# A change to a kernel

A Trainium2 kernel in Tile for eight cores. Each change is traced through the code before it is run; then its result is given, and at the end why.

## The inputs

From the reference program:

~~~python
D_MODEL = 1024
BATCH = 1
SEQ = 512
DEPTH = 1
GRID_W = 64
CTX_LEN = 256
D_A = D_MODEL
HEAD_A = 64
H_A = D_A // HEAD_A
R_W = 64
R_A = 64
R_G = 128
SHIFT_W = 3
GN_EPS = 64e-5
D_B = D_MODEL
CHUNK = 128
G_B = 8
C_B = D_B // G_B
N_EXP = 16
CAP_FACTOR = 2
D_FF = 2 * D_MODEL
N_RWKV = 3 * D_A + 2 * R_W + 2 * R_A + R_G
N_IN = N_RWKV + 2 * D_B + 2 * D_MODEL
ALPHA = (2 * DEPTH) ** 0.25
BETA = (8 * DEPTH) ** -0.25
LN_EPS = 1e-5
kernel_name = "hybrid_rwkv7_gmlp_ecmoe_diffusion_block"
_first_inputs = setup_float32
_narrow_inputs = setup_float32
~~~

The reference program's inputs, by name, type and shape, before any split over the cores:

~~~text
x: bfloat16 [1, 512, 1024]
c: bfloat16 [1, 1024]
ctx: bfloat16 [1, 256, 1024]
c_ctx: bfloat16 [1024]
ada_w: bfloat16 [1, 1024, 6144]
ada_b: bfloat16 [1, 6144]
w_in: bfloat16 [1, 1024, 7552]
shift_conv: bfloat16 [1, 3, 3456]
w0: bfloat16 [1, 2, 1024]
w2: bfloat16 [1, 2, 64, 1024]
a0: bfloat16 [1, 2, 1024]
a2: bfloat16 [1, 2, 64, 1024]
g2: bfloat16 [1, 128, 1024]
k_k: bfloat16 [1, 1024]
k_a: bfloat16 [1, 1024]
r_k: bfloat16 [1, 16, 64]
lnx_g: bfloat16 [1, 1024]
lnx_b: bfloat16 [1, 1024]
sgu_ln_g: bfloat16 [1, 1024]
sgu_ln_b: bfloat16 [1, 1024]
sgu_w: bfloat16 [1, 8, 128, 128]
sgu_b: bfloat16 [1, 8, 128]
w_branch_a: bfloat16 [1, 1024, 1024]
w_branch_b: bfloat16 [1, 1024, 1024]
w_out: bfloat16 [1, 1024, 1024]
ln1_g: bfloat16 [1, 1024]
ln1_b: bfloat16 [1, 1024]
router_w: bfloat16 [1, 1024, 16]
exp_w1: bfloat16 [1, 16, 1024, 2048]
exp_w3: bfloat16 [1, 16, 1024, 2048]
exp_w2: bfloat16 [1, 16, 2048, 1024]
ln2_g: bfloat16 [1, 1024]
ln2_b: bfloat16 [1, 1024]
~~~

## The kernel

This version passes the check below. Parts that the changes do not touch are left out, as marked.

~~~python
import math
import ml_dtypes
import numpy as np
import concourse.bass as bass
import concourse.tile as tile
from concourse import mybir
BF = mybir.dt.bfloat16
F32 = mybir.dt.float32
AF = mybir.ActivationFunctionType
OP = mybir.AluOpType
AX = mybir.AxisListType
ALL8 = ("core_a", "core_b", "hbm")
GROUPS = [list(range(8))]
C0 = math.exp(-0.5)
ALPHA = 2.0 ** 0.25
LN_EPS = 1e-5
GN_EPS = 64e-5
# ... lines 18 to 75 left out
def kernel(tc, ins, outs):
    nc = tc.nc
    V, S, G, T = nc.vector, nc.scalar, nc.gpsimd, nc.tensor
    tb, tl, tf = _tables()
    tb_d = nc.inline_tensor(tb, name="tabb")
    tl_d = nc.inline_tensor(tl, name="tabl")
    tf_d = nc.inline_tensor(tf, name="tabf")
# ... lines 83 to 89 stand in the diff
        def ps(shape, dt=F32):
            return psp.tile(shape, dt, tag="b", name="psb")
        cb = pers.tile([128, tb.shape[1]], BF, name="cb")
        cf = pers.tile([128, 448], F32, name="cf")
        ident = cb[:, 0:128]
        bdm = cb[:, 128:256]
# ... lines 96 to 100 left out
        hones = cb[:, 1664:1666]
        identf = cf[:, 0:128]
        iota64 = cf[:, 128:192]
        rowsel = [cf[0:2, 192:320], cf[0:2, 320:448]]
# ... lines 105 to 107 left out
        def evict(dst, src):
            flip[0] ^= 1
            if flip[0]:
                S.copy(dst, src)
            else:
# ... lines 113 to 118 stand in the diff
            nc.sync.dma_start(out=crow[8:16, :], in_=ins["c_ctx"].rearrange("(k p) -> k p", p=128))
# ... lines 120 to 133 stand in the diff
            G.dma_start(out=cf[:], in_=tf_d[:])
            win_d = ins["w_in"][0].rearrange("(k p) c -> p k c", p=128)
            win = early.tile([128, 8, 768], BF, name="win")
            win2 = early.tile([128, 8, 512], BF, name="win2")
            nc.sync.dma_start(out=win[:, :, 384:768], in_=win_d[:, :, 3072:3456])
# ... lines 139 to 157 left out
            T.transpose(pc[:], crs[:], ident[0:16, 0:16])
            cs = st.tile([128, 2, 8], BF, name="cs")
            V.tensor_copy(cs[:].rearrange("p m k -> p (m k)"), pc[:])
            pm0 = ps([2, 512])
            pm1 = ps([2, 256])
# ... lines 163 to 173 stand in the diff
            modf = modall[:].rearrange("p r f -> p (r f)")
            shc = ins["shift_conv"][0]
# ... lines 176 to 179 left out
            for slot, base in ((1, 1024), (2, 2048), (0, 0)):
                di = nc.sync.dma_start(out=win[:, :, 128 * slot:128 * slot + 128],
# ... lines 182 to 197 left out
            g2s = st.tile([128, 128], BF, name="g2s")
            nc.sync.dma_start(out=g2s[:], in_=ins["g2"][0])
            sguw = st.tile([128, 128], BF, name="sguw")
            nc.sync.dma_start(out=sguw[:], in_=ins["sgu_w"][0, 0])
            bvec = st.tile([128, 4, 128], BF, name="bvec")
# ... lines 203 to 221 stand in the diff
            V.tensor_copy(col[:], prow[:])
            omka = st.tile([128, 1], F32, name="omka")
            V.tensor_scalar(omka[:], col[:, 23:24], -1.0, 1.0, OP.mult, OP.add)
# ... lines 225 to 241 stand in the diff
            kS = st.tile([128, 768], BF, name="kS")
            vS = st.tile([128, 768], BF, name="vS")
            rS = st.tile([128, 512], BF, name="rS")
# ... lines 245 to 288 stand in the diff
                    pw = ps([128, hi - lo])
                    T.matmul(pw[:], w2s[64 * d:64 * d + 64, :], dwT[64 * d:64 * d + 64, lo:hi], start=True, stop=True)
                    S.activation(sgt[:, lo:hi], pw[:], AF.Sigmoid, bias=col[:, 18 + d:19 + d])
                    pa = ps([128, hi - lo])
                    T.matmul(pa[:], a2s[64 * d:64 * d + 64, :], daT[64 * d:64 * d + 64, lo:hi], start=True, stop=True)
# ... lines 294 to 316 stand in the diff
            V.tensor_tensor(vsq[:], vmv[:, :, 0], vmv[:, :, 0], OP.mult)
            V.tensor_tensor(vstat[:, :, 1], vmv[:, :, 1], vsq[:], OP.add)
            V.tensor_copy(vstat[:, :, 0], vmv[:, :, 0])
            pvs = ps([8, 128])
            T.transpose(pvs[:], vstat[:].rearrange("p a b -> p (a b)"), identf)
            vsT = st.tile([8, 128], F32, name="vsT")
            V.tensor_copy(vsT[:], pvs[:])
            vsall = st.tile([8, 8, 128], F32, name="vsall")
# ... lines 325 to 436 stand in the diff
            XT = rw.tile([128, 2, 2, 6, 64], BF, name="XT")
            XX = rw.tile([128, 2, 2, 6, 64], BF, name="XX")
            GT = rw.tile([128, 2, 2, 6, 64], BF, name="GT")
            bc6 = lambda m: m.unsqueeze(1).to_broadcast([128, 6, 64])
# ... lines 441 to 471 left out
            for lv in range(5):
# ... lines 473 to 479 left out
                for d in range(2):
                    for h in range(2):
# ... lines 482 to 486 left out
                        S.copy(XT[:, d, h, :, :], px_[:])
                        if lv < 4:
                            py_ = ps([128, 6, 64])
                            T.matmul(py_[:], ident, XX[:, d, h, :, :], start=True, stop=False, skip_group_check=True)
                            for i in range(6):
# ... lines 492 to 497 stand in the diff
                            pA = ps([128, 4, 128])
                            for i in range(n):
                                for h in range(2):
                                    for q in HP:
                                        T.matmul(pA[q, i, 64 * h:64 * h + 64], AT[d][q, h, i0 + i, 2, :],
                                                 vtok[q, i0 + i, 64 * h:64 * h + 64], start=True, stop=True)
                            S.copy(Z[d][:, i0:i0 + n, 128:256], pA[:, 0:n, :])
            for d in range(2):
                for i2 in range(3):
                    pz = ps([128, 2, 2, 128])
# ... lines 508 to 544 left out
            pY = []
            for h in range(2):
                py = ps([128, 4, 64])
                pY.append(py)
                for i in range(4):
                    for d in range(2):
                        for c in range(2):
                            q = HP[c]
# ... lines 553 to 558 stand in the diff
            for s in range(11):
                for d in range(2):
                    ch = order[d][s]
                    i, c = ch // 2, ch % 2
                    dst = STx[:, d, order[d][s + 1], :]
                    if s == 0:
                        V.tensor_copy(dst, NP[:, d, c, i, :])
                    else:
# ... lines 567 to 570 left out
                        V.scalar_tensor_tensor(dst, pS[:], PC[:, d, ch:ch + 1], NP[:, d, c, i, :], OP.mult, OP.add)
                    prev[d] = dst
            for h in range(2):
                hs = HP[h]
                for d in range(2):
                    for ch in order[d][4:]:
# ... lines 577 to 645 stand in the diff
        h2 = late.tile([64, 1024], BF, name="h2")
        lnv = late.tile([64, 4, 1024], BF, name="lnv")
        for j, n in enumerate(("ln1_g", "ln1_b", "ln2_g", "ln2_b")):
            S.dma_start(out=lnv[:, j, :], in_=ins[n].broadcast_to([64, 1024]))
        rwt = late.tile([128, 8, 16], BF, name="rwt")
# ... lines 651 to 659 stand in the diff
            rs_ = pool.tile([64, 1], F32, name=f"lrs{tag}")
            for hh in range(2):
                V.bn_stats(stt_[:, hh, :], src[:, 512 * hh:512 * hh + 512])
            V.bn_aggr(mv_[:], stt_[:].rearrange("p a b -> p (a b)"))
            V.tensor_scalar(rs_[:], mv_[:, 1:2], LN_EPS, None, OP.add)
            rsqrt(rs_[:], rs_[:], 1, 64)
            V.tensor_scalar(src, src, mv_[:, 0:1], rs_[:], OP.subtract, OP.mult)
            V.tensor_tensor(src, src, gi, OP.mult)
            V.tensor_tensor(out_, src, bi, OP.add)
        with tc.tile_pool(name="mix", bufs=1) as mx:
# ... lines 670 to 705 stand in the diff
            V.tensor_copy(h2f[:], x1[:])
            V.tensor_scalar(mb[:, 2, :], mb[:, 2, :], 1.0, None, OP.add)
            ln_rows(mx, h2f[:], h2[:], mb[:, 2, :], mb[:, 1, :], "b")
            pT = ps([128, 8, 64], BF)
# ... lines 710 to 730 left out
            with tc.collective(replica_groups=GROUPS, shared_outs=[afx[:], h2all[:]], sems=2) as cc:
                i0 = cc.remote_dma_broadcast_einops(
                    h2all[:], h2[:],
                    remote_sem=cc.sems[0], repeat="R (i p) c -> S (R p) i c", sizes={"p": 16})
                i1 = cc.remote_dma_broadcast_einops(afx[:], afT[:], remote_sem=cc.sems[1], rearrange="R (S e) (i p) -> S e (i R p)", sizes={"p": 16})
                cc.wait_inc(cc.sems[0], i0, acquire=[h2all[:]])
                cc.wait_inc(cc.sems[1], i1, acquire=[afx[:]])
        with tc.tile_pool(name="moe", bufs=1) as me:
# ... lines 739 to 781 left out
            for f in range(4):
                p1 = ps([128, 512])
                p3 = ps([128, 512])
                for wi, pp in ((0, p1), (1, p3)):
                    for k in range(8):
                        for e in range(2):
                            T.matmul(pp[64 * e:64 * e + 64, :], xeT[:, k, 64 * e:64 * e + 64], wtile[4 * f + 2 * wi + e][:, k, :],
# ... lines 789 to 796 stand in the diff
                for k in range(8):
                    T.transpose(ph[:, k, :], hid[:, 128 * (8 * q + k):128 * (8 * q + k) + 128], ident)
                evict(hidT[:, 8 * q:8 * q + 8, :], ph[:])
            py = [ps([128, 512]), ps([128, 512])]
            for kk in range(16):
                for nh in range(2):
                    for e in range(2):
                        T.matmul(py[nh][64 * e:64 * e + 64, :], hidT[:, kk, 64 * e:64 * e + 64],
                                 wtile[16 + 2 * (kk // 4) + e][:, kk % 4, 512 * nh:512 * nh + 512],
# ... lines 806 to 812 stand in the diff
                for nh in range(2):
                    pp = ps([128, 512])
                    T.matmul(pp[:], selT[:, i, :], ye[:, 512 * nh:512 * nh + 512], start=True, stop=True)
                    evict(part[:, i, 512 * nh:512 * nh + 512], pp[:])
            prx = me.tile([64, 8, 1024], BF, name="prx")
            with tc.collective(replica_groups=GROUPS, shared_outs=[prx[:]], sems=1) as cc:
                inc = cc.remote_dma_broadcast_einops(
                    prx[:], part[:],
                    remote_sem=cc.sems[0], rearrange="R (S p) i c -> S (i p) R c")
                cc.wait_inc(cc.sems[0], inc, acquire=[prx[:]])
# ... lines 823 to 833 left out
            with tc.collective(replica_groups=GROUPS, shared_outs=[oall[:]], sems=1) as cc:
                inc = cc.remote_dma_broadcast_einops(oall[:], ob[:], remote_sem=cc.sems[0], repeat="R p f -> S p R f")
                cc.wait_inc(cc.sems[0], inc, acquire=[oall[:]])
            od = outs[0][0].rearrange("(i r p) f -> i p r f", r=8, p=16)
# ... lines 838 to 840 stand in the diff
~~~

## The check

Each version is built for the chip and then run in the instruction-level simulator with its race detector on. The run must end, and the outputs must be finite and agree with the reference within bounds. A version can fail by a data race, a semaphore race, a deadlock, NaN or inf, wrong values, a read of memory that it has not written, or a refusal by the build. The simulator fills memory that was never written with NaN and refuses most reads of bytes that still belong to an earlier tile. Tile gives a tile its slot at its first write; tiles of one tag take their slots in the order in which the code first writes them, while other ready work may be reordered; a deadlock over slots is found when the kernel is built.

## Change 1, to the kernel above

~~~diff
--- before.py
+++ after.py
@@ -83,7 +83,7 @@
     pid = nc.sync.partition_id()
     ins = {k: v[tuple(slice(None) for _ in v.shape)] for k, v in ins.items()}
     with tc.tile_pool(name="pers", bufs=1) as pers, \
-         tc.tile_pool(name="ringA", bufs=6) as ringA, \
+         tc.tile_pool(name="ringA", bufs=4) as ringA, \
          tc.tile_pool(name="ps", bufs=8, space=bass.MemoryType.PSUM) as psp:
         def after(a, b):
             tc.add_manual_dep(a.ins, b.ins.name, mybir.DependencyInfo(mybir.DependencyClass.Sync, mybir.DependencyReason.DATA))
@@ -113,6 +113,43 @@
                 V.tensor_copy(dst, src)
         def rsqrt(out, in_, n, p=128):
             G.tensor_tensor(out, in_, negh[0:p, 0:n], OP.pow)
+        w1d, w3d, w2d = ins["exp_w1"][0], ins["exp_w3"][0], ins["exp_w2"][0]
+        wsrc = []
+        for f in range(4):
+            for wd in (w1d, w3d):
+                for e in range(2):
+                    wsrc.append(wd[e].rearrange("(k p) f -> p k f", p=128)[:, :, 512 * f:512 * f + 512])
+        for kq in range(4):
+            for e in range(2):
+                wsrc.append(w2d[e].rearrange("(k p) f -> p k f", p=128)[:, 4 * kq:4 * kq + 4, :])
+        wtile = []
+        wdma = []
+        def wload(pool, n):
+            for _ in range(n):
+                src = wsrc[len(wtile)]
+                kn = src.shape[1]
+                wt = pool.tile([128, kn, 4096 // kn], BF, tag="w", name="wt")
+                wtile.append(wt)
+                for j in range(2):
+                    ks = slice(kn // 2 * j, kn // 2 * j + kn // 2)
+                    di = nc.sync.dma_start(out=wt[:, ks, :], in_=src[:, ks, :])
+                    if len(wdma) >= 3:
+                        after(di, wdma[-3])
+                    wdma.append(di)
+        ringB_cm = tc.tile_pool(name="ringB", bufs=6, side="right")
+        def tok_mm(src3, wj, pool):
+            pT = ps([128, 8, 64], BF)
+            for r in range(8):
+                T.transpose(pT[:, r, :], src3(r), ident[0:64, 0:64])
+            sT = pool.tile([128, 8, 64], BF, name=f"sT{wj}")
+            V.tensor_copy(sT[:], pT[:])
+            res = []
+            for nh in range(2):
+                pp = ps([64, 512])
+                for r in range(8):
+                    T.matmul(pp[:], sT[:, r, :], wbt[2 * wj + r // 4][:, r % 4, 512 * nh:512 * nh + 512], start=(r == 0), stop=(r == 7))
+                res.append(pp)
+            return res
         with tc.tile_pool(name="st", bufs=1) as st:
             crow = st.tile([16, 128], BF, name="crow")
             nc.sync.dma_start(out=crow[0:8, :], in_=ins["c"].rearrange("o (k p) -> (o k) p", p=128))
@@ -120,14 +157,16 @@
             adab = st.tile([2, 768], BF, name="adab")
             nc.sync.dma_start(out=adab[:], in_=ins["ada_b"].broadcast_to([2, 768]))
             G.dma_start(out=cb[:, 0:256], in_=tb_d[:, 0:256])
-            early_cm = tc.tile_pool(name="early", bufs=1)
+            mid_cm = tc.tile_pool(name="mid", bufs=1)
+            mid = mid_cm.__enter__()
+            early_cm = tc.tile_pool(name="early", bufs=1, side="right")
             early = early_cm.__enter__()
-            xt = early.tile([128, 6, 1024], BF, name="xt")
+            xt = early.tile([128, 6, 1024], BF, tag="xt", name="xt")
             nc.sync.dma_start(out=xt[:, 4:6, :], in_=ins["ctx"][0].rearrange("(i p) d -> p i d", p=128))
             for i in range(2):
                 nc.sync.dma_start(out=xt[:, 2 * i:2 * i + 2, :],
                                   in_=ins["x"][0].rearrange("(i p) d -> p i d", p=128)[:, 2 * i:2 * i + 2, :])
-            ada = early.tile([128, 8, 768], BF, name="ada")
+            ada = early.tile([128, 8, 768], BF, tag="ada", name="ada")
             adw = ins["ada_w"][0].rearrange("(k p) c -> p k c", p=128)
             for q in range(4):
                 nc.sync.dma_start(out=ada[:, 2 * q:2 * q + 2, :], in_=adw[:, 2 * q:2 * q + 2, :])
@@ -163,11 +202,27 @@
             for k in range(8):
                 T.matmul(pm0[:], cs[:, :, k], ada[:, k, 0:512], start=(k == 0), stop=(k == 7))
                 T.matmul(pm1[:], cs[:, :, k], ada[:, k, 512:768], start=(k == 0), stop=(k == 7))
-            modsb = st.tile([2, 768], F32, name="modsb")
+            modsb = st.tile([2, 768], BF, name="modsb")
             V.tensor_tensor(modsb[:, 0:512], pm0[:], adab[:, 0:512], OP.add)
             modi = V.tensor_tensor(modsb[:, 512:768], pm1[:], adab[:, 512:768], OP.add)
-            modall = early.tile([2, 8, 768], F32, name="modall")
+            modall = early.tile([2, 8, 768], BF, name="modall")
             mb = pers.tile([64, 4, 1024], BF, name="mb")
+            sel2 = st.tile([2, 64], BF, name="sel2")
+            G.memset(sel2[:], 0.0)
+            G.memset(sel2[0:1, :], 1.0)
+            hT = early.tile([128, 8, 768], BF, name="hT")
+            pts = []
+            def htrans(k):
+                pt = ps([128, 768], BF)
+                for i in (4, 5, 0, 1, 2, 3):
+                    T.transpose(pt[:, 128 * i:128 * i + 128], xt[:, i, 128 * k:128 * k + 128], ident)
+                pts.append(pt)
+            def hevict(k):
+                pt = pts[k]
+                S.activation(hT[:, k, 0:512], pt[:, 0:512], AF.Identity, bias=mcol[:, k, 0:1], scale=mcol[:, 8 + k, 0:1])
+                V.tensor_scalar(hT[:, k, 512:768], pt[:, 512:768], mcol[:, 8 + k, 1:2], mcol[:, k, 1:2], OP.mult, OP.add)
+            for k in range(4):
+                htrans(k)
             with tc.collective(replica_groups=GROUPS, shared_outs=[modall[:]], sems=1) as cc:
                 inc = cc.remote_dma_broadcast_einops(modall[:], modsb[:], remote_sem=cc.sems[0], repeat="R p f -> S p R f")
                 cc.wait_inc(cc.sems[0], inc, acquire=[modall[:]])
@@ -203,19 +258,28 @@
             for j, n in enumerate(("lnx_g", "lnx_b", "sgu_ln_g", "sgu_ln_b")):
                 nc.sync.dma_start(out=bvec[:, j, :], in_=ins[n].broadcast_to([128, 128]))
             wbt = []
+            wbsrc = []
             for n in ("w_branch_b", "w_branch_a", "w_out"):
                 wv = ins[n][0].rearrange("(k p) c -> p k c", p=128)
-                for q in range(2):
+                wbsrc += [wv[:, 4 * q:4 * q + 4, :] for q in range(2)]
+            def wbload(n):
+                for _ in range(n):
+                    src = wbsrc[len(wbt)]
                     wt = ringA.tile([128, 4, 1024], BF, tag="w", name="wb")
                     wbt.append(wt)
                     for j in range(2):
-                        nc.sync.dma_start(out=wt[:, 2 * j:2 * j + 2, :], in_=wv[:, 4 * q + 2 * j:4 * q + 2 * j + 2, :])
-            pmc = ps([128, 16, 2])
+                        nc.sync.dma_start(out=wt[:, 2 * j:2 * j + 2, :], in_=src[:, 2 * j:2 * j + 2, :])
+            wbload(4)
+            pmc = ps([128, 16, 2], BF)
             for j in range(16):
-                T.transpose(pmc[:, j, :], modf[:, 128 * j:128 * j + 128], identf[0:2, 0:2])
+                T.transpose(pmc[:, j, :], modf[:, 128 * j:128 * j + 128], ident[0:2, 0:2])
             mcol = st.tile([128, 16, 2], F32, name="mcol")
             V.tensor_copy(mcol[:, 0:8, :], pmc[:, 0:8, :])
             V.tensor_scalar(mcol[:, 8:16, :], pmc[:, 8:16, :], 1.0, None, OP.add)
+            for k in range(8):
+                if k >= 4:
+                    htrans(k)
+                hevict(k)
             prow = ps([128, 32], BF)
             T.transpose(prow[:], rows[:], ident[0:32, 0:32])
             col = st.tile([128, 32], F32, name="col")
@@ -225,17 +289,6 @@
             diag = st.tile([128, 18, 128], BF, name="diag")
             for j in range(18):
                 V.tensor_scalar(diag[:, j, :], ident, col[:, j:j + 1], None, OP.mult)
-            psw = ps([128, 128], BF)
-            T.transpose(psw[:], sguw[:], ident)
-            sguT = st.tile([128, 128], BF, name="sguT")
-            V.tensor_copy(sguT[:], psw[:])
-            hT = early.tile([128, 8, 768], BF, name="hT")
-            for k in range(8):
-                pt = ps([128, 768], BF)
-                for i in range(6):
-                    T.transpose(pt[:, 128 * i:128 * i + 128], xt[:, i, 128 * k:128 * k + 128], ident)
-                S.activation(hT[:, k, 0:512], pt[:, 0:512], AF.Identity, bias=mcol[:, k, 0:1], scale=mcol[:, 8 + k, 0:1])
-                V.tensor_scalar(hT[:, k, 512:768], pt[:, 512:768], mcol[:, 8 + k, 1:2], mcol[:, k, 1:2], OP.mult, OP.add)
             zp = early.tile([128, 6, 772], BF, name="zp")
             for c0 in (0, 513, 514, 771):
                 G.memset(zp[:, :, c0:c0 + 1], 0.0)
@@ -245,44 +298,27 @@
             dwT = st.tile([128, 768], BF, name="dwT")
             daT = st.tile([128, 768], BF, name="daT")
             dgT = st.tile([128, 512], BF, name="dgT")
-            def proj(c, ctx):
+            XC = ((0, 512), (512, 768))
+            sg, aa = [], []
+            def projA(c):
                 px = ps([128, 512])
                 for k in range(8):
                     T.matmul(px[:], win[:, k, 128 * c:128 * c + 128], hT[:, k, 0:512], start=(k == 0), stop=(k == 7))
                 S.copy(zp[:, c, 1:513], px[:])
-                sx = ps([128, 512])
-                for j in range(3):
-                    T.matmul(sx[:], diag[:, 3 * c + j, :], zp[:, c, j:j + 512], start=(j == 0), stop=(j == 2))
-                sc = None
-                if ctx:
-                    pcx = ps([128, 256])
-                    for k in range(8):
-                        T.matmul(pcx[:], win[:, k, 128 * c:128 * c + 128], hT[:, k, 512:768], start=(k == 0), stop=(k == 7))
-                    V.tensor_copy(zp[:, c, 515:771], pcx[:])
-                    sc = ps([128, 256])
+                if c in (0, 5):
+                    return
+                pcx = ps([128, 256])
+                for k in range(8):
+                    T.matmul(pcx[:], win[:, k, 128 * c:128 * c + 128], hT[:, k, 512:768], start=(k == 0), stop=(k == 7))
+                V.tensor_copy(zp[:, c, 515:771], pcx[:])
+            def projB(c, put):
+                for lo, hi in XC if c not in (0, 5) else XC[:1]:
+                    sx = ps([128, hi - lo])
+                    o = 0 if lo == 0 else 514
                     for j in range(3):
-                        T.matmul(sc[:], diag[:, 3 * c + j, :], zp[:, c, 514 + j:514 + j + 256], start=(j == 0), stop=(j == 2))
-                return sx, sc
-            sx, sc = proj(3, True)
-            S.activation(dwT[:, 0:512], sx[:], AF.Tanh)
-            S.activation(dwT[:, 512:768], sc[:], AF.Tanh)
-            sx, sc = proj(4, True)
-            V.tensor_copy(daT[:, 0:512], sx[:])
-            V.tensor_copy(daT[:, 512:768], sc[:])
-            sx, sc = proj(1, True)
-            V.tensor_copy(kS[:, 0:512], sx[:])
-            V.tensor_copy(kS[:, 512:768], sc[:])
-            sx, sc = proj(2, True)
-            V.tensor_copy(vS[:, 0:512], sx[:])
-            V.tensor_copy(vS[:, 512:768], sc[:])
-            sx, _ = proj(0, False)
-            V.tensor_copy(rS[:], sx[:])
-            sx, _ = proj(5, False)
-            S.activation(dgT[:], sx[:], AF.Sigmoid)
-            XC = ((0, 512), (512, 768))
-            sg = []
-            aa = []
-            for d in range(2):
+                        T.matmul(sx[:], diag[:, 3 * c + j, :], zp[:, c, o + j:o + j + hi - lo], start=(j == 0), stop=(j == 2))
+                    put(lo, hi, sx)
+            def decay(d):
                 sgt = st.tile([128, 768], F32, name=f"sg{d}")
                 at = st.tile([128, 768], BF, name=f"aa{d}")
                 for lo, hi in XC:
@@ -294,23 +330,115 @@
                     S.activation(at[:, lo:hi], pa[:], AF.Sigmoid, bias=col[:, 20 + d:21 + d])
                 sg.append(sgt)
                 aa.append(at)
+            vput = lambda dst: (lambda lo, hi, sx: V.tensor_copy(dst[:, lo:hi], sx[:]))
+            projA(3)
+            projA(4)
+            projB(3, lambda lo, hi, sx: S.activation(dwT[:, lo:hi], sx[:], AF.Tanh))
+            projA(1)
+            projB(4, vput(daT))
+            decay(0)
+            projA(2)
+            projB(1, vput(kS))
+            decay(1)
+            projA(0)
+            projB(2, vput(vS))
+            projA(5)
+            projB(0, vput(rS))
+            projB(5, lambda lo, hi, sx: S.activation(dgT[:, lo:hi], sx[:], AF.Sigmoid))
+            for j in range(8):
+                pr = ps([64, 512])
+                T.matmul(pr[:], sel2[:], modf[:, 2048 + 512 * j:2560 + 512 * j], start=True, stop=True)
+                S.copy(mb[:].rearrange("p a b -> p (a b)")[:, 512 * j:512 * j + 512], pr[:])
+            tF = early.tile([128, 4, 768], F32, tag="ada", name="tF")
+            tB = early.tile([128, 8, 768], BF, tag="xt", name="tB")
+            cmask = mid.tile([128, 768], BF, name="cmask")
+            G.memset(cmask[:], 1.0)
+            G.memset(cmask[:].rearrange("p (n t) -> p n t", t=64)[:, :, 0:1], 0.0)
+            kraw = tB[:, 4, :]
+            V.tensor_scalar(kraw[:], kS[:], col[:, 22:23], None, OP.mult)
+            ksq = tB[:, 5, :]
+            V.tensor_tensor(ksq[:], kraw[:], kraw[:], OP.mult)
+            lns = tF[:, 3, :]
+            S.preload_act_table_set("natural_log_exp_and_others")
+            for lo, hi in XC:
+                pk = ps([128, hi - lo])
+                T.matmul(pk[:], bdm, ksq[:, lo:hi], start=True, stop=True)
+                V.tensor_scalar(lns[:, lo:hi], pk[:], 1e-12, None, OP.max)
+                S.activation(lns[:, lo:hi], lns[:, lo:hi], AF.Ln)
+            S.activation(lns[:], lns[:], AF.Exp, scale=-0.5)
+            kk = tB[:, 6, :]
+            V.scalar_tensor_tensor(kk[:], kS[:], col[:, 22:23], lns[:], OP.mult, OP.mult)
+            kkn = tB[:, 7, :]
+            V.tensor_scalar(kkn[:], kk[:], -1.0, None, OP.mult)
+            rk = mid.tile([128, 512], BF, name="rk")
+            vtok = mid.tile([128, 6, 128], BF, name="vtok")
+            pv = ps([128, 768], BF)
+            for i in range(6):
+                T.transpose(pv[:, 128 * i:128 * i + 128], vS[:, 128 * i:128 * i + 128], ident)
+            S.copy(vtok[:].rearrange("p a b -> p (a b)"), pv[:])
+            PC = mid.tile([128, 2, 12], F32, name="PC")
+            KR, BT, KT, Z, Bt, Kt = [], [], [], [], [], []
+            ch3 = lambda t: t.rearrange("p (n t) -> p n t", t=64)
+            for d in range(2):
+                cum = tF[:, 0, :]
+                ex = tF[:, 1, :]
+                V.tensor_tensor_scan(cum[:], cmask[:], sg[d][:], 0.0, OP.mult, OP.add)
+                S.activation(PC[:, d, :], ch3(cum[:])[:, :, 63], AF.Exp, scale=-C0)
+                if d == 0:
+                    V.tensor_tensor(ex[:], cum[:], sg[d][:], OP.subtract)
+                    inn, exx = cum, ex
+                else:
+                    V.tensor_tensor(ch3(ex[:]), ch3(cum[:])[:, :, 63:64].to_broadcast([128, 12, 64]), ch3(cum[:]), OP.subtract)
+                    inn = tF[:, 2, :]
+                    V.tensor_tensor(inn[:], ex[:], sg[d][:], OP.add)
+                    exx = ex
+                e1 = tB[:, d, :]
+                e2 = tB[:, 2 + d, :]
+                S.activation(e1[:], exx[:], AF.Exp, scale=-C0)
+                lastexp = S.activation(e2[:], inn[:], AF.Exp, scale=C0)
+                if d == 0:
+                    er = mid.tile([128, 512], BF, name="er_")
+                    S.activation(er[:], inn[:, 0:512], AF.Exp, scale=-C0)
+                else:
+                    er = e1
+                kr = mid.tile([128, 2, 768], BF, name=f"kr{d}")
+                bt = mid.tile([128, 768], BF, name=f"bt{d}")
+                kt = mid.tile([128, 768], BF, name=f"kt{d}")
+                tm = tB[:, 4, :]
+                tm2 = tB[:, 5, :]
+                V.tensor_tensor(kr[:, 0, :], kkn[:], e1[:], OP.mult)
+                V.tensor_tensor(kr[:, 1, 0:512], rS[:], er[:, 0:512], OP.mult)
+                V.tensor_tensor(tm[:], kk[:], aa[d][:], OP.mult)
+                V.tensor_tensor(bt[:], tm[:], e2[:], OP.mult)
+                V.tensor_scalar(tm2[:], aa[d][:], col[:, 23:24], omka[:], OP.mult, OP.add)
+                V.tensor_tensor(tm2[:], tm2[:], kS[:], OP.mult)
+                if d == 0:
+                    V.scalar_tensor_tensor(rk[:], tm2[:, 0:512], col[:, 24:25], rS[:], OP.mult, OP.mult)
+                V.tensor_tensor(kt[:], tm2[:], e2[:], OP.mult)
+                zt = mid.tile([128, 6, 256], BF, name=f"z{d}")
+                btk = mid.tile([128, 6, 128], BF, name=f"btk{d}")
+                ktk = mid.tile([128, 6, 128], BF, name=f"ktk{d}")
+                for src, dst in ((kr[:, 0, :], zt[:, :, 0:128]), (bt[:], btk[:]), (kt[:], ktk[:])):
+                    pt = ps([128, 6, 128], BF)
+                    for i in range(6):
+                        T.transpose(pt[:, i, :], src[:, 128 * i:128 * i + 128], ident)
+                    S.copy(dst, pt[:])
+                KR.append(kr); BT.append(bt); KT.append(kt); Z.append(zt); Bt.append(btk); Kt.append(ktk)
             xsrc = st.tile([128, 4, 384], BF, name="xsrc")
-            uu = st.tile([128, 4, 128], BF, name="uu")
-            vv = st.tile([128, 4, 128], F32, name="vv")
+            uv = st.tile([128, 4, 256], F32, name="uv")
             ef = st.tile([128, 4, 256], BF, name="ef")
-            ef2 = st.tile([128, 4, 256], BF, name="ef2")
             vst = st.tile([128, 4, 6], F32, name="vst")
             vmv = st.tile([128, 4, 2], F32, name="vmv")
             for i in range(4):
                 pz = ps([128, 512])
                 for k in range(8):
                     T.matmul(pz[:], hT[:, k, 128 * i:128 * i + 128], win2[:, k, :], start=(k == 0), stop=(k == 7))
-                S.activation(ef[:, i, :], pz[:, 0:256], AF.Erf, scale=1.0 / math.sqrt(2.0))
+                ai = S.activation(ef[:, i, :], pz[:, 0:256], AF.Erf, scale=1.0 / math.sqrt(2.0))
+                if i == 0:
+                    tc.add_manual_dep(ai.ins, lastexp.ins.name, mybir.DependencyInfo(mybir.DependencyClass.NoSync, mybir.DependencyReason.SCHED_ONLY))
                 S.activation(xsrc[:, i, 0:256], pz[:, 256:512], AF.Sigmoid)
-                V.tensor_scalar(ef2[:, i, :], ef[:, i, :], 0.5, 0.5, OP.mult, OP.add)
-                V.tensor_tensor(uu[:, i, :], pz[:, 0:128], ef2[:, i, 0:128], OP.mult)
-                V.tensor_tensor(vv[:, i, :], pz[:, 128:256], ef2[:, i, 128:256], OP.mult)
-                V.bn_stats(vst[:, i, :], vv[:, i, :])
+                V.scalar_tensor_tensor(uv[:, i, :], ef[:, i, :], 1.0, pz[:, 0:256], OP.add, OP.mult)
+                V.bn_stats(vst[:, i, :], uv[:, i, 128:256])
                 V.bn_aggr(vmv[:, i, :], vst[:, i, :])
             vsq = st.tile([128, 4], F32, name="vsq")
             vstat = st.tile([128, 4, 2], F32, name="vstat")
@@ -325,112 +453,11 @@
             with tc.collective(replica_groups=GROUPS, shared_outs=[vsall[:]], sems=1) as cc:
                 inc = cc.remote_dma_broadcast_einops(vsall[:], vsT[:], remote_sem=cc.sems[0], repeat="R p f -> S p R f")
                 cc.wait_inc(cc.sems[0], inc, acquire=[vsall[:]])
-            pvg = ps([128, 4, 2])
-            for r in range(8):
-                T.matmul(pvg[:].rearrange("p a b -> p (a b)"), vsall[:, r, :], identf[0:8, 0:8], start=(r == 0), stop=(r == 7))
-            vg = st.tile([128, 4, 2], F32, name="vg")
-            V.tensor_scalar(vg[:], pvg[:], 0.125, None, OP.mult)
-            vm2 = st.tile([128, 4], F32, name="vm2")
-            V.tensor_tensor(vm2[:], vg[:, :, 0], vg[:, :, 0], OP.mult)
-            V.tensor_tensor(vm2[:], vg[:, :, 1], vm2[:], OP.subtract)
-            V.tensor_scalar(vm2[:], vm2[:], 0.0, LN_EPS, OP.max, OP.add)
-            vrs = st.tile([128, 4], F32, name="vrs")
-            rsqrt(vrs[:], vm2[:], 4)
-            vn = st.tile([128, 4, 128], BF, name="vn")
-            for i in range(4):
-                V.tensor_scalar(vv[:, i, :], vv[:, i, :], vg[:, i, 0:1], vrs[:, i:i + 1], OP.subtract, OP.mult)
-            V.tensor_tensor(vv[:], vv[:], bvec[:, 2:3, :].to_broadcast([128, 4, 128]), OP.mult)
-            V.tensor_tensor(vn[:], vv[:], bvec[:, 3:4, :].to_broadcast([128, 4, 128]), OP.add)
-            pyg = ps([128, 4, 128])
-            for i in range(4):
-                T.matmul(pyg[:, i, :], sguT[:], vn[:, i, :], start=True, stop=True)
-            V.scalar_tensor_tensor(xsrc[:, :, 256:384], pyg[:], col[:, 25:26], uu[:], OP.add, OP.mult)
-            for j in range(8):
-                pr = ps([64, 512])
-                T.matmul(pr[:], rowsel[0][:, 0:64], modf[:, 2048 + 512 * j:2560 + 512 * j], start=True, stop=True)
-                S.copy(mb[:].rearrange("p a b -> p (a b)")[:, 512 * j:512 * j + 512], pr[:])
-            xg = pers.tile([64, 8, 384], BF, name="xg")
-            with tc.collective(replica_groups=GROUPS, shared_outs=[xg[:]], sems=1) as cc:
-                inc = cc.remote_dma_broadcast_einops(
-                    xg[:], xsrc[:],
-                    remote_sem=cc.sems[0], rearrange="R (S p) i c -> S (i p) R c")
-                cc.wait_inc(cc.sems[0], inc, acquire=[xg[:]])
             early_cm.__exit__(None, None, None)
-            rw_cm = tc.tile_pool(name="rw", bufs=1, reuse_waits="tile")
+            rw_cm = tc.tile_pool(name="rw", bufs=1)
             rw = rw_cm.__enter__()
-            cmask = rw.tile([128, 768], BF, name="cmask")
-            G.memset(cmask[:], 1.0)
-            G.memset(cmask[:].rearrange("p (n t) -> p n t", t=64)[:, :, 0:1], 0.0)
-            kraw = rw.tile([128, 768], BF, tag="tm_", name="kraw")
-            V.tensor_scalar(kraw[:], kS[:], col[:, 22:23], None, OP.mult)
-            ksq = rw.tile([128, 768], BF, tag="tm2_", name="ksq")
-            V.tensor_tensor(ksq[:], kraw[:], kraw[:], OP.mult)
-            lns = rw.tile([128, 768], F32, tag="ex_", name="lns")
-            S.preload_act_table_set("natural_log_exp_and_others")
-            for lo, hi in XC:
-                pk = ps([128, hi - lo])
-                T.matmul(pk[:], bdm, ksq[:, lo:hi], start=True, stop=True)
-                V.tensor_scalar(lns[:, lo:hi], pk[:], 1e-12, None, OP.max)
-                S.activation(lns[:, lo:hi], lns[:, lo:hi], AF.Ln)
-            S.activation(lns[:], lns[:], AF.Exp, scale=-0.5)
-            kk = rw.tile([128, 768], BF, name="kk")
-            V.scalar_tensor_tensor(kk[:], kS[:], col[:, 22:23], lns[:], OP.mult, OP.mult)
-            kkn = rw.tile([128, 768], BF, name="kkn")
-            V.tensor_scalar(kkn[:], kk[:], -1.0, None, OP.mult)
-            rk = rw.tile([128, 512], BF, name="rk")
-            vtok = rw.tile([128, 6, 128], BF, name="vtok")
-            pv = ps([128, 768], BF)
-            for i in range(6):
-                T.transpose(pv[:, 128 * i:128 * i + 128], vS[:, 128 * i:128 * i + 128], ident)
-            S.copy(vtok[:].rearrange("p a b -> p (a b)"), pv[:])
-            PC = rw.tile([128, 2, 12], F32, name="PC")
-            KR, BT, KT, Z, Bt, Kt = [], [], [], [], [], []
-            ch3 = lambda t: t.rearrange("p (n t) -> p n t", t=64)
-            for d in range(2):
-                cum = rw.tile([128, 768], F32, name="cum_")
-                ex = rw.tile([128, 768], F32, name="ex_")
-                V.tensor_tensor_scan(cum[:], cmask[:], sg[d][:], 0.0, OP.mult, OP.add)
-                S.activation(PC[:, d, :], ch3(cum[:])[:, :, 63], AF.Exp, scale=-C0)
-                if d == 0:
-                    V.tensor_tensor(ex[:], cum[:], sg[d][:], OP.subtract)
-                    inn, exx = cum, ex
-                else:
-                    V.tensor_tensor(ch3(ex[:]), ch3(cum[:])[:, :, 63:64].to_broadcast([128, 12, 64]), ch3(cum[:]), OP.subtract)
-                    inn = rw.tile([128, 768], F32, name="in1_")
-                    V.tensor_tensor(inn[:], ex[:], sg[d][:], OP.add)
-                    exx = ex
-                e1 = rw.tile([128, 768], BF, name=f"e1_{d}")
-                e2 = rw.tile([128, 768], BF, name=f"e2_{d}")
-                S.activation(e1[:], exx[:], AF.Exp, scale=-C0)
-                S.activation(e2[:], inn[:], AF.Exp, scale=C0)
-                if d == 0:
-                    er = rw.tile([128, 512], BF, name="er_")
-                    S.activation(er[:], inn[:, 0:512], AF.Exp, scale=-C0)
-                else:
-                    er = e1
-                kr = rw.tile([128, 2, 768], BF, name=f"kr{d}")
-                bt = rw.tile([128, 768], BF, name=f"bt{d}")
-                kt = rw.tile([128, 768], BF, name=f"kt{d}")
-                tm = rw.tile([128, 768], BF, name="tm_")
-                tm2 = rw.tile([128, 768], BF, name="tm2_")
-                V.tensor_tensor(kr[:, 0, :], kkn[:], e1[:], OP.mult)
-                V.tensor_tensor(kr[:, 1, 0:512], rS[:], er[:, 0:512], OP.mult)
-                V.tensor_tensor(tm[:], kk[:], aa[d][:], OP.mult)
-                V.tensor_tensor(bt[:], tm[:], e2[:], OP.mult)
-                V.tensor_scalar(tm2[:], aa[d][:], col[:, 23:24], omka[:], OP.mult, OP.add)
-                V.tensor_tensor(tm2[:], tm2[:], kS[:], OP.mult)
-                if d == 0:
-                    V.scalar_tensor_tensor(rk[:], tm2[:, 0:512], col[:, 24:25], rS[:], OP.mult, OP.mult)
-                V.tensor_tensor(kt[:], tm2[:], e2[:], OP.mult)
-                zt = rw.tile([128, 6, 256], BF, name=f"z{d}")
-                btk = rw.tile([128, 6, 128], BF, name=f"btk{d}")
-                ktk = rw.tile([128, 6, 128], BF, name=f"ktk{d}")
-                for src, dst in ((kr[:, 0, :], zt[:, :, 0:128]), (bt[:], btk[:]), (kt[:], ktk[:])):
-                    pt = ps([128, 6, 128], BF)
-                    for i in range(6):
-                        T.transpose(pt[:, i, :], src[:, 128 * i:128 * i + 128], ident)
-                    S.copy(dst, pt[:])
-                KR.append(kr); BT.append(bt); KT.append(kt); Z.append(zt); Bt.append(btk); Kt.append(ktk)
+            ringB = ringB_cm.__enter__()
+            wload(ringB, 6)
             HP = (slice(0, 64), slice(64, 128))
             AT = [rw.tile([128, 2, 6, 4, 64], BF, name=f"AT{d}") for d in range(2)]
             AA = rw.tile([128, 2, 2, 6, 64], BF, name="AA")
@@ -492,6 +519,39 @@
                                 for q in HP:
                                     T.matmul(py_[q, i, :], GT[q, d, h, i, :], XX[q, d, h, i, :], start=False, stop=True, skip_group_check=True)
                             evict(XX[:, d, h, :, :], py_[:])
+                if lv == 1:
+                    psw = ps([128, 128], BF)
+                    T.transpose(psw[:], sguw[:], ident)
+                    sguT = st.tile([128, 128], BF, name="sguT")
+                    V.tensor_scalar(sguT[:], psw[:], 0.5, None, OP.mult)
+                    hsb = st.tile([128, 1], F32, name="hsb")
+                    V.tensor_scalar(hsb[:], col[:, 25:26], 0.5, None, OP.mult)
+                    pvg = ps([128, 4, 2])
+                    for r in range(8):
+                        T.matmul(pvg[:].rearrange("p a b -> p (a b)"), vsall[:, r, :], identf[0:8, 0:8], start=(r == 0), stop=(r == 7))
+                    vg = st.tile([128, 4, 2], F32, name="vg")
+                    V.tensor_scalar(vg[:], pvg[:], 0.125, None, OP.mult)
+                    vm2 = st.tile([128, 4], F32, name="vm2")
+                    V.tensor_tensor(vm2[:], vg[:, :, 0], vg[:, :, 0], OP.mult)
+                    V.tensor_tensor(vm2[:], vg[:, :, 1], vm2[:], OP.subtract)
+                    V.tensor_scalar(vm2[:], vm2[:], 0.0, 4.0 * LN_EPS, OP.max, OP.add)
+                    vrs = st.tile([128, 4], F32, name="vrs")
+                    rsqrt(vrs[:], vm2[:], 4)
+                    vn = st.tile([128, 4, 128], BF, name="vn")
+                    for i in range(4):
+                        V.tensor_scalar(uv[:, i, 128:256], uv[:, i, 128:256], vg[:, i, 0:1], vrs[:, i:i + 1], OP.subtract, OP.mult)
+                    V.tensor_tensor(uv[:, :, 128:256], uv[:, :, 128:256], bvec[:, 2:3, :].to_broadcast([128, 4, 128]), OP.mult)
+                    V.tensor_tensor(vn[:], uv[:, :, 128:256], bvec[:, 3:4, :].to_broadcast([128, 4, 128]), OP.add)
+                    pyg = ps([128, 4, 128])
+                    for i in range(4):
+                        T.matmul(pyg[:, i, :], sguT[:], vn[:, i, :], start=True, stop=True)
+                    V.scalar_tensor_tensor(xsrc[:, :, 256:384], pyg[:], hsb[:], uv[:, :, 0:128], OP.add, OP.mult)
+                    xg = pers.tile([64, 8, 384], BF, name="xg")
+                    with tc.collective(replica_groups=GROUPS, shared_outs=[xg[:]], sems=1) as cc:
+                        inc = cc.remote_dma_broadcast_einops(
+                            xg[:], xsrc[:],
+                            remote_sem=cc.sems[0], rearrange="R (S p) i c -> S (i p) R c")
+                        cc.wait_inc(cc.sems[0], inc, acquire=[xg[:]])
                 if lv == 0:
                     for d in range(2):
                         for i0, n in ((0, 4), (4, 2)):
@@ -553,6 +613,28 @@
                             T.matmul(py[q, i, :], AT[d][q, h, i, 1, :], Z[d][q, i, 128 + 64 * h:192 + 64 * h],
                                      start=(i + d == 0), stop=False, skip_group_check=True)
                             T.matmul(py[q, i, :], AT[d][q, h, i, 3, :], vtok[q, i, HP[h]], start=False, stop=False, skip_group_check=True)
+            mg = pers.tile([64, 1024], BF, name="mg")
+            pB = tok_mm(lambda r: xg[:, r, 256:384], 0, pers)
+            for nh in range(2):
+                V.tensor_tensor(mg[:, 512 * nh:512 * nh + 512].rearrange("p (r c) -> p r c", c=128),
+                                pB[nh][:].rearrange("p (r c) -> p r c", c=128), xg[:, 4 * nh:4 * nh + 4, 128:256], OP.mult)
+            wbload(2)
+            pb = ps([128, 4, 2])
+            for i in range(4):
+                T.matmul(pb[:, i, :], rk[:, 128 * i:128 * i + 128], hones, start=True, stop=True)
+            bon = rw.tile([128, 8], F32, name="bon")
+            V.tensor_copy(bon[:], pb[:].rearrange("p a b -> p (a b)"))
+            pg = ps([128, 4, 128])
+            for i in range(4):
+                T.matmul(pg[:, i, :], dgT[:, 128 * i:128 * i + 128], g2s[:], start=True, stop=True)
+            bv = rw.tile([128, 8, 64], F32, name="bv")
+            V.tensor_tensor(bv[:], vtok[:, 0:4, :].rearrange("p a (h v) -> p (a h) v", h=2), bon[:].unsqueeze(2).to_broadcast([128, 8, 64]), OP.mult)
+            V.tensor_tensor(bv[:].rearrange("p (a h) v -> p a (h v)", h=2), bv[:].rearrange("p (a h) v -> p a (h v)", h=2),
+                            bvec[:, 1:2, :].to_broadcast([128, 4, 128]), OP.add)
+            gp = rw.tile([128, 4, 128], F32, name="gp")
+            V.tensor_tensor(gp[:], pg[:], bvec[:, 0:1, :].to_broadcast([128, 4, 128]), OP.mult)
+            bvf = bv[:].rearrange("p (a h) v -> p a (h v)", h=2)
+            V.tensor_tensor(bvf, bvf, pg[:], OP.mult)
             STx = rw.tile([128, 2, 12, 64], BF, name="STx")
             order = {0: [8, 9, 10, 11, 0, 1, 2, 3, 4, 5, 6, 7], 1: [11, 10, 9, 8, 7, 6, 5, 4, 3, 2, 1, 0]}
             prev = [None, None]
@@ -577,69 +659,32 @@
                         i, c = ch // 2, ch % 2
                         T.matmul(pY[h][HP[c], i, :], Q[hs, d, i, c, :], STx[hs, d, ch, :],
                                  start=False, stop=(d == 1), skip_group_check=True)
-            pb = ps([128, 4, 2])
-            for i in range(4):
-                T.matmul(pb[:, i, :], rk[:, 128 * i:128 * i + 128], hones, start=True, stop=True)
-            bon = rw.tile([128, 8], F32, name="bon")
-            V.tensor_copy(bon[:], pb[:].rearrange("p a b -> p (a b)"))
-            pg = ps([128, 4, 128])
-            for i in range(4):
-                T.matmul(pg[:, i, :], dgT[:, 128 * i:128 * i + 128], g2s[:], start=True, stop=True)
-            bv = rw.tile([128, 8, 64], F32, name="bv")
-            V.tensor_tensor(bv[:], vtok[:, 0:4, :].rearrange("p a (h v) -> p (a h) v", h=2), bon[:].unsqueeze(2).to_broadcast([128, 8, 64]), OP.mult)
-            V.tensor_tensor(bv[:].rearrange("p (a h) v -> p a (h v)", h=2), bv[:].rearrange("p (a h) v -> p a (h v)", h=2),
-                            bvec[:, 1:2, :].to_broadcast([128, 4, 128]), OP.add)
-            ym = rw.tile([128, 2, 4], F32, name="ym")
-            yv = rw.tile([128, 2, 4], F32, name="yv")
-            yr = rw.tile([128, 2, 4], F32, name="yr")
+            gst = rw.tile([128, 8, 6], F32, name="gst")
+            gmv = rw.tile([128, 8, 2], F32, name="gmv")
+            yr = rw.tile([128, 8], F32, name="yr")
             yc = rw.tile([128, 4, 2, 64], F32, name="yc")
-            yq = rw.tile([128, 2, 4, 64], F32, name="yq")
             for h in range(2):
-                ych = yc[:, :, h, :]
-                V.reduce_sum(ym[:, h, :], pY[h][:], axis=AX.X)
-                V.tensor_scalar(ym[:, h, :], ym[:, h, :], 1.0 / 64, None, OP.mult)
-                V.tensor_tensor(ych, pY[h][:], ym[:, h, :].unsqueeze(2).to_broadcast([128, 4, 64]), OP.subtract)
-                S.activation(yq[:, h, :, :], ych, AF.Square)
-                V.reduce_sum(yv[:, h, :], yq[:, h, :, :], axis=AX.X)
-            V.tensor_scalar(yv[:], yv[:], 1.0 / 64, GN_EPS, OP.mult, OP.add)
-            rsqrt(yr[:].rearrange("p h i -> p (h i)"), yv[:].rearrange("p h i -> p (h i)"), 8)
+                for i in range(4):
+                    V.bn_stats(gst[:, 4 * h + i, :], pY[h][:, i, :])
+                    V.bn_aggr(gmv[:, 4 * h + i, :], gst[:, 4 * h + i, :])
+            V.tensor_scalar(yr[:], gmv[:, :, 1], GN_EPS, None, OP.add)
+            rsqrt(yr[:], yr[:], 8)
             for h in range(2):
-                V.tensor_tensor(yc[:, :, h, :], yc[:, :, h, :], yr[:, h, :].unsqueeze(2).to_broadcast([128, 4, 64]), OP.mult)
+                for i in range(4):
+                    j = 4 * h + i
+                    V.tensor_scalar(yc[:, i, h, :], pY[h][:, i, :], gmv[:, j, 0:1], yr[:, j:j + 1], OP.subtract, OP.mult)
             ycf = yc[:].rearrange("p a h v -> p a (h v)")
-            V.tensor_tensor(ycf, ycf, bvec[:, 0:1, :].to_broadcast([128, 4, 128]), OP.mult)
-            V.tensor_tensor(ycf, ycf, bv[:].rearrange("p (a h) v -> p a (h v)", h=2), OP.add)
+            V.tensor_tensor(ycf, ycf, gp[:], OP.mult)
             ya = st.tile([128, 4, 128], BF, name="ya")
-            V.tensor_tensor(ya[:], ycf, pg[:], OP.mult)
+            V.tensor_tensor(ya[:], ycf, bvf, OP.add)
             rw_cm.__exit__(None, None, None)
+            mid_cm.__exit__(None, None, None)
             yax = pers.tile([64, 8, 128], BF, name="yax")
             with tc.collective(replica_groups=GROUPS, shared_outs=[yax[:]], sems=1) as cc:
                 inc = cc.remote_dma_broadcast_einops(
                     yax[:], ya[:],
                     remote_sem=cc.sems[0], rearrange="R (S p) i c -> S (i p) R c")
                 cc.wait_inc(cc.sems[0], inc, acquire=[yax[:]])
-        w1d, w3d, w2d = ins["exp_w1"][0], ins["exp_w3"][0], ins["exp_w2"][0]
-        wsrc = []
-        for f in range(4):
-            for wd in (w1d, w3d):
-                for e in range(2):
-                    wsrc.append(wd[e].rearrange("(k p) f -> p k f", p=128)[:, :, 512 * f:512 * f + 512])
-        for kq in range(4):
-            for e in range(2):
-                wsrc.append(w2d[e].rearrange("(k p) f -> p k f", p=128)[:, 4 * kq:4 * kq + 4, :])
-        wtile = []
-        wdma = []
-        def wload(pool, n):
-            for _ in range(n):
-                src = wsrc[len(wtile)]
-                kn = src.shape[1]
-                wt = pool.tile([128, kn, 4096 // kn], BF, tag="w", name="wt")
-                wtile.append(wt)
-                for j in range(2):
-                    ks = slice(kn // 2 * j, kn // 2 * j + kn // 2)
-                    di = nc.sync.dma_start(out=wt[:, ks, :], in_=src[:, ks, :])
-                    if len(wdma) >= 3:
-                        after(di, wdma[-3])
-                    wdma.append(di)
         late_cm = tc.tile_pool(name="late", bufs=1)
         late = late_cm.__enter__()
         x1 = late.tile([64, 1024], F32, name="x1")
@@ -651,9 +696,9 @@
         S.dma_start(out=rwt[:], in_=ins["router_w"][0].rearrange("(k p) e -> p k e", p=128))
         selT = late.tile([128, 4, 128], BF, name="selT")
         ye = late.tile([128, 1024], BF, name="ye")
-        ringB_cm = tc.tile_pool(name="ringB", bufs=10)
-        ringB = ringB_cm.__enter__()
-        wload(ringB, 10)
+        ringC_cm = tc.tile_pool(name="ringC", bufs=6)
+        ringC = ringC_cm.__enter__()
+        wload(ringC, 6)
         def ln_rows(pool, src, out_, gi, bi, tag):
             stt_ = pool.tile([64, 2, 6], F32, name=f"lst{tag}")
             mv_ = pool.tile([64, 2], F32, name=f"lmv{tag}")
@@ -670,36 +715,18 @@
             xo = mx.tile([64, 1024], BF, name="xo")
             for i in range(4):
                 nc.sync.dma_start(out=xo[16 * i:16 * i + 16, :], in_=ins["x"][0, bass.ds(pid * 16 + 128 * i, 16), :])
-            def tok_mm(src3, wj):
-                pT = ps([128, 8, 64], BF)
-                for r in range(8):
-                    T.transpose(pT[:, r, :], src3(r), ident[0:64, 0:64])
-                sT = mx.tile([128, 8, 64], BF, name=f"sT{wj}")
-                V.tensor_copy(sT[:], pT[:])
-                res = []
-                for nh in range(2):
-                    pp = ps([64, 512])
-                    for r in range(8):
-                        T.matmul(pp[:], sT[:, r, :], wbt[2 * wj + r // 4][:, r % 4, 512 * nh:512 * nh + 512], start=(r == 0), stop=(r == 7))
-                    res.append(pp)
-                return res
-            mg = mx.tile([64, 1024], F32, name="mg")
             mgb = mx.tile([64, 1024], BF, name="mgb")
             tmpm = mx.tile([64, 1024], F32, name="tmpm")
-            pB = tok_mm(lambda r: xg[:, r, 256:384], 0)
-            for nh in range(2):
-                V.tensor_tensor(mg[:, 512 * nh:512 * nh + 512].rearrange("p (r c) -> p r c", c=128),
-                                pB[nh][:].rearrange("p (r c) -> p r c", c=128), xg[:, 4 * nh:4 * nh + 4, 128:256], OP.mult)
-            pAa = tok_mm(lambda r: yax[:, r, :], 1)
+            pAa = tok_mm(lambda r: yax[:, r, :], 1, mx)
             for nh in range(2):
                 V.tensor_tensor(tmpm[:, 512 * nh:512 * nh + 512].rearrange("p (r c) -> p r c", c=128),
                                 pAa[nh][:].rearrange("p (r c) -> p r c", c=128), xg[:, 4 * nh:4 * nh + 4, 0:128], OP.mult)
             V.tensor_tensor(mgb[:], tmpm[:], mg[:], OP.add)
-            pO = tok_mm(lambda r: mgb[:, 128 * r:128 * r + 128], 2)
+            pO = tok_mm(lambda r: mgb[:, 128 * r:128 * r + 128], 2, mx)
             for nh in range(2):
                 sl = slice(512 * nh, 512 * nh + 512)
                 V.tensor_tensor(tmpm[:, sl], pO[nh][:], mb[:, 0, sl], OP.mult)
-            wload(ringA, 6)
+            wload(ringA, 4)
             V.scalar_tensor_tensor(x1[:], xo[:], ALPHA, tmpm[:], OP.mult, OP.add)
             ln_rows(mx, x1[:], x1[:], lnv[:, 0, :], lnv[:, 1, :], "a")
             h2f = mx.tile([64, 1024], F32, name="h2f")
@@ -789,8 +816,10 @@
                                      start=(k == 0), stop=(k == 7), skip_group_check=True)
                 S.activation(sl1[:], p1[:], AF.Silu)
                 V.tensor_tensor(hid[:, 512 * f:512 * f + 512], sl1[:], p3[:], OP.mult)
-                if f < 2:
-                    wload(ringB, 4)
+                if f == 1:
+                    wload(ringB, 6)
+                if f == 2:
+                    wload(ringC, 2)
             hidT = me.tile([128, 16, 128], BF, name="hidT")
             for q in range(2):
                 ph = ps([128, 8, 128], BF)
@@ -806,7 +835,7 @@
                                  start=(kk == 0), stop=(kk == 15), skip_group_check=True)
             for nh in range(2):
                 evict(ye[:, 512 * nh:512 * nh + 512], py[nh][:])
-        ringB_cm.__exit__(None, None, None)
+        ringC_cm.__exit__(None, None, None)
         with tc.tile_pool(name="fin", bufs=1) as me:
             part = me.tile([128, 4, 1024], BF, name="part")
             for i in range(4):
@@ -838,3 +867,4 @@
             for i in range(4):
                 (nc.sync, S)[i % 2].dma_start(out=od[i], in_=oall[16 * i:16 * i + 16, :, :])
         late_cm.__exit__(None, None, None)
+        ringB_cm.__exit__(None, None, None)
~~~

### Trace

1. The diff, in order:
   - ringA goes from 6 to 4 slots.
   - `wsrc`, `wload` and `tok_mm` move up, and `ringB` becomes a 6-slot pool on the right side.
   - Pool `mid` is new, `early` moves right, and tags "xt" and "ada" are named.
   - `modsb` and `modall` become BF, and `sel2`, `htrans` and `hevict` are new.
   - `wbload` splits the branch weights 4 + 2.
   - `proj` becomes `projA`/`projB`. The decay preparation moves before the sgu part, into `mid`, `tF` and `tB`.
   - `uu`, `vv` and `ef2` become `uv`. The sgu tail moves to `lv == 1`.
   - `rw` loses its temporaries, and `ringB` is opened beside it with six loads.
   - Branch b, `gp` and `bvf` move before the scan. Group norm uses `bn_stats`.
   - `ringC` (6 slots) is new, and the expert loads are re-dealt.

2. Weight order. The loads are 6 (ringB), 6 (ringC), 4 (ringA), 6 (ringB) and 2 (ringC), 24 in all. `wsrc` holds 16 + 8 = 24. Trip f=0 reads tiles 0-3 and f=1 reads 4-7, so after f=1 all six ringB tiles are spent, and `wload(ringB, 6)` puts 16-21 there. After f=2, `wload(ringC, 2)` replaces 6 and 7, read at f=1. Trip f=3 reads 12-15 in ringA. The second product reads 16-23. Every slot's last reader is written before its next load.

3. ringA. `wbload(4)` fills four slots; `wbload(2)` needs `wbt[0]` and `wbt[1]`, whose readers are in `tok_mm(..., 0, pers)`, just above it. `wload(ringA, 4)` follows `tok_mm` 1 and 2. No cycle.

4. PSUM, 8 slots of tag "b". Four `htrans` tiles wait for `mcol` while `pmc` takes another, and `hevict(0..3)` precede or alternate with `htrans(4..7)`. Later the two `pY` are held beside `pT`, two `pp`, `pb` and `pg`: at most seven, and each of the others is read out by code written before the scan. No slot needs a later instruction to free it.

5. Could `tB` or `tF` overwrite live data? `tB` [128,8,768] BF is 12288 B, as is `xt`; `tF` [128,4,768] F32 is 12288 B, as is `ada`. The last reader of `xt` is `htrans(7)` and of `ada` the `pm1` loop, both earlier. Inside, d=1 reuses rows 0-2 of `tF` and 4, 5 of `tB`, within one tile, where accesses are tracked. Everything printed that reads `early` (`modf`, `hT`, `win2`, `kk`) stands before `early_cm.__exit__`. This closes for the printed lines.

6. Arithmetic. `uv` is (erf+1)·z, twice gelu. `4.0 * LN_EPS` makes the normalisation of the doubled v exact. `sguT` and `hsb` carry 0.5, which cancels the doubled u. `gp` = gamma·g and `bvf` = (bonus+beta)·g give the old `ya`. `sel2` has row 0 at 1 and row 1 at 0, the old row selection. `add_manual_dep(ai.ins, lastexp.ins.name, ...)` the order of the arguments is as in `after(a, b)`, but the class is NoSync: the first is only scheduled behind the second. `scalar_tensor_tensor` on `ef` and `pz` has a single PSUM input. `modf` and `ident` are both BF, and each `pmc` pair of 2-byte elements fills one word. Nothing wrong here.

7. Space while `early` is open, bytes per partition. pers: cb at least 3332, cf 1792, mb 8192, xg 6144, mg 2048, sT0 1024, yax 2048 = 24580. ringA: 4·8192 = 32768.
   - st, printed: crow 256, adab 1536, cs 32, modsb 1536, sel2 128, g2s 256, sguw 256, bvec 1024, mcol 128, col 128, omka 32, diag 4608 = 9920.
   - kS, vS, dwT, daT 6144 and rS, dgT 2048; sg 6144, aa 3072; xsrc 3072, uv 4096, ef 2048: running 36544.
   - vst 96, vmv, vsq, vstat 96, vsT 512, vsall 4096; sguT 256, hsb, vg, vm2, vrs 128, vn 1024, ya 1024: 43776.
   - mid: cmask 1536, rk 1024, vtok 1536, PC 96, er_ 1024, then twice 12288 (kr 3072, bt 1536, kt 1536, z 3072, btk 1536, ktk 1536) = 29792.
   - early: five of 12288 (xt, ada, win, modall, hT), win2 8192, zp 9264 = 78896.
   The sum is 209812. The Trainium skill gives about 208 KiB usable on trn2 (224 less 16 for DMA descriptors), 212992. About 3 KiB is left for the unprinted tiles; tight.

8. Space while `rw` is open. `ringB_cm.__enter__()` stands right after `rw` opens, with `mid`, `st`, ringA and pers all still open: `mid_cm.__exit__` comes only after `ya`. ringB: 6·8192 = 49152.
   - rw, printed: AT 2·6144 = 12288, AA 3072, XT, XX, GT 9216, bon 32, bv 2048, gp 2048, STx 3072, gst 192, gmv 64, yr 32, yc 2048 = 34112.
   - Sum: 24580 + 32768 + 43776 + 29792 + 34112 + 49152 = 214180.
   That is about 1,300 above the usable space of about 208 KiB, before any unprinted tile.

9. Do unprinted tiles add to it? `NP[:, d, c, i, :]` spans 2·2·6·64 elements, at least 3072 B even in BF; `Q[hs, d, i, c, :]` has 2·4·2·64, about 2048 B. `w2s`, `a2s`, `rows` and `crs` are further small ones. Their declarations are in left-out lines, but the printed code reads them. The total nears 220000 B, some 7 KiB over.

10. Does the same count fit the version before? pers 21508, ringA 49152, st printed about 46176. rw: 29792 of the tiles now in `mid`, 21504 of temporaries, and 33920 of the rest. Together about 202050, with NP and Q about 207200: under 212992. The change removes 16384 (ringA), 21504 (temporaries) and about 2400 (st), and adds 49152 (ringB) and 3072 (pers): a net rise near 12 KiB, where about 6 KiB was free. The count agrees with a passing version before.

11. Late phase: ringA 4 + ringB 6 + ringC 6 is 16 slots, as 6 + 10 was; pers grows 3072, while `mix` loses its F32 `mg`. Small growth.

12. Weighing: no race, stale read or slot cycle was found in the printed lines. The riskiest order, ringB over the bytes of `early`, is carried by the pool reuse. The one finding is the overlap of `ringB` with `rw`, `mid` and `st`, which exceeds the usable partition. It is met at the build, on every schedule. What remains open is whether the builder reserves the whole 16 KiB. The forecast is a refusal for lack of space.

Verdict before the run: the build refuses it (chance of passing: 36 in 100).

### Result

The version was refused by the build.

~~~text
ValueError: Not enough space for pool "ringB" with 48 kb per partition, max_allocated=0 in MemoryType.SB. There was 36.625 kb per partition left
Pool allocated at kernel.py:508
~~~

## Trying a fix

Step 8 found it: `ringB`'s six 8192-byte slots are the message's 48 kb, requested while `rw`, `mid`, `st`, `ringA` and `pers` are open; 36.625 kb remained. Four slots take 32 kb. Two slots move to `ringC`, which opens after those inner pools close.

~~~diff
--- before.py
+++ after.py
@@ -137,5 +137,5 @@
                         after(di, wdma[-3])
                     wdma.append(di)
-        ringB_cm = tc.tile_pool(name="ringB", bufs=6, side="right")
+        ringB_cm = tc.tile_pool(name="ringB", bufs=4, side="right")
         def tok_mm(src3, wj, pool):
             pT = ps([128, 8, 64], BF)
@@ -458,5 +458,5 @@
             rw = rw_cm.__enter__()
             ringB = ringB_cm.__enter__()
-            wload(ringB, 6)
+            wload(ringB, 4)
             HP = (slice(0, 64), slice(64, 128))
             AT = [rw.tile([128, 2, 6, 4, 64], BF, name=f"AT{d}") for d in range(2)]
@@ -697,7 +697,7 @@
         selT = late.tile([128, 4, 128], BF, name="selT")
         ye = late.tile([128, 1024], BF, name="ye")
-        ringC_cm = tc.tile_pool(name="ringC", bufs=6)
+        ringC_cm = tc.tile_pool(name="ringC", bufs=8)
         ringC = ringC_cm.__enter__()
-        wload(ringC, 6)
+        wload(ringC, 8)
         def ln_rows(pool, src, out_, gi, bi, tag):
             stt_ = pool.tile([64, 2, 6], F32, name=f"lst{tag}")
@@ -817,8 +817,8 @@
                 S.activation(sl1[:], p1[:], AF.Silu)
                 V.tensor_tensor(hid[:, 512 * f:512 * f + 512], sl1[:], p3[:], OP.mult)
+                if f == 0:
+                    wload(ringB, 4)
                 if f == 1:
-                    wload(ringB, 6)
-                if f == 2:
-                    wload(ringC, 2)
+                    wload(ringC, 4)
             hidT = me.tile([128, 16, 128], BF, name="hidT")
             for q in range(2):
~~~

The four slots leave 4.625 kb. Loads 4 + 8 + 4 + 4 + 4 still make 24: after f=0 `ringB` replaces tiles 0-3, after f=1 `ringC` replaces 4-7, all already read. The late phase keeps 16 ring slots, so its total does not change from the failing version. The remaining risk is a fault that the refusal hid, in the moved collectives, the PSUM order or the unprinted lines; a pass is more likely than not. Chance of passing: 77 in 100.

The patched version passed the check.

The pass confirms that 4 + 8 + 4 + 4 + 4 loads fit and are ordered; the patched version was not run on a chip. It cures the fault for the check. Tiles 4 and 5 give up their overlap with `rw`. Opening `ringB` after `mid_cm.__exit__` would be another place. The forecast's "its total does not change" holds only until `ringC` closes: in `fin` two slots fewer stay open.

## Why change 1 failed

Pools that are open together must fit in one partition together, and a new pool may take only what the open ones leave. That rule is the message's. Before the change `ringB` opened only in the late phase, after `rw` and `st` had closed, so its slots never stood beside theirs.

On a chip. The build refuses this version, so no program exists and nothing reaches a chip.

The trace in hindsight. The forecast of the trace was right. Step 8 decided it: its printed sum, 214180 B, recounts correctly and already exceeds 212992.

Step 9, "some 7 KiB over", is false: the message gives 48 − 36.625 = 11.375 KiB. That step leaned on left-out declarations, and its estimate undercounted them.

Step 10, "about 6 KiB was free", is false: the net rise of 12128 B less the shortfall of 11648 B leaves 480 B. Its 202050, its 207200 and its rise near 12 KiB recount correctly.

Step 11, "Small growth", holds while `moe` is open, where the rise is 3072 B. In `mix` the sum falls by 2048 B, since `mix` loses 4096 B of `mg` and 1024 B of `sT0`. In `fin` it rises by 35840 B, since the six ringB slots now stay open to the end; with the four of the patched version the rise is 19456 B. Step 5's "reuses rows 0-2 of `tF`" is one row too many: row 2 is written only at d=1. Neither slip bears on the refusal.

The patched version keeps every `early` tile of step 7 and passes, so that tight total fits with its unprinted tiles. The doubt over the reserve in step 12 no longer matters: the space left is reported directly.

To carry over. When a change opens a pool earlier or keeps it open longer, add up in bytes every pool still open at that `__enter__` and at each later one while it stays open, and compare the net rise with the space the earlier version had free. A printed sum that is already over the limit is decisive, and left-out tiles only add to it.
